# A change to a kernel

A Trainium2 kernel in raw Bass. Each change is traced through the code before it is run; then its result is given, and at the end why.

## The inputs

From the reference program:

~~~python
D_MODEL = 1024
BATCH = 1
SEQ = 512
DEPTH = 1
DEC_BATCH = 8
DEC_SEQ = 4
PAST_LEN = 256
PAGE_SIZE = 128
HEAD_DIM = 64
N_HEADS_FOX = 8
N_HEADS_DIL = 8
W_FOX = N_HEADS_FOX * HEAD_DIM
W_DIL = N_HEADS_DIL * HEAD_DIM
D_MIX = W_FOX + W_DIL
N_IN = 3 * W_FOX + 3 * W_DIL + N_HEADS_FOX
DIL_CONFIGS = ((128, 1), (512, 4), (2048, 16))
MAX_WINDOW = 2048
Q_BLOCK = 128
N_BUCKETS = 32
MAX_DISTANCE = 2048
N_KEYS = 128
N_EXPERTS = N_KEYS * N_KEYS
PEER_HEADS = 8
PEER_TOPK = 16
D_QUERY = 256
PEER_BLOCK = 256
RMS_EPS = 1e-6
FORGET_BIAS_INIT = 3.0
kernel_name = "hymba_fox_dilated_peer_step"
_drawn_inputs = setup_inputs
def setup_inputs(seed: int = 0) -> dict:
    key = jax.random.key(seed)
    ks = jax.random.split(key, 24)
    f32 = jnp.float32
    n_pages = PAST_LEN // PAGE_SIZE
    n_used = DEC_BATCH * n_pages
    n_pool = n_used + max(1, n_used // 4)
    win_buf = min(MAX_WINDOW, PAST_LEN)
    def nrm(k, shape, scale):
        return jax.random.normal(k, shape, f32) * scale
    return {
        "x_prompt": nrm(ks[0], (BATCH, SEQ, D_MODEL), 1.0),
        "x_sample": nrm(ks[1], (DEC_BATCH, DEC_SEQ, D_MODEL), 1.0),
        "cache_k_fox": nrm(ks[2], (DEPTH, n_pool, PAGE_SIZE, N_HEADS_FOX, HEAD_DIM), 1.0),
        "cache_v_fox": nrm(ks[3], (DEPTH, n_pool, PAGE_SIZE, N_HEADS_FOX, HEAD_DIM), 1.0),
        "cache_logf_fox": jax.nn.log_sigmoid(FORGET_BIAS_INIT + nrm(ks[4], (DEPTH, n_pool, PAGE_SIZE, N_HEADS_FOX), 1.0)),
        "cache_k_win": nrm(ks[5], (DEPTH, DEC_BATCH, win_buf, N_HEADS_DIL, HEAD_DIM), 1.0),
        "cache_v_win": nrm(ks[6], (DEPTH, DEC_BATCH, win_buf, N_HEADS_DIL, HEAD_DIM), 1.0),
        "page_table": jax.random.permutation(ks[7], n_pool)[:n_used].reshape(DEC_BATCH, n_pages).astype(jnp.int32),
        "g_attn": 1.0 + nrm(ks[8], (DEPTH, D_MODEL), 0.02),
        "w_in": nrm(ks[9], (DEPTH, D_MODEL, N_IN), D_MODEL ** -0.5),
        "b_fgate": FORGET_BIAS_INIT + nrm(ks[10], (DEPTH, N_HEADS_FOX), 0.1),
        "g_out_fox": 1.0 + nrm(ks[11], (DEPTH, W_FOX), 0.02),
        "g_out_dil": 1.0 + nrm(ks[12], (DEPTH, W_DIL), 0.02),
        "w_out": nrm(ks[13], (DEPTH, D_MIX, D_MODEL), D_MIX ** -0.5),
        "rel_bias": nrm(ks[14], (N_BUCKETS, N_HEADS_DIL), 0.5),
        "g_ffn": 1.0 + nrm(ks[15], (DEPTH, D_MODEL), 0.02),
        "w_query": nrm(ks[16], (DEPTH, D_MODEL, PEER_HEADS * D_QUERY), D_MODEL ** -0.5),
        "sub_keys": nrm(ks[17], (DEPTH, 2, N_KEYS, D_QUERY // 2), (D_QUERY // 2) ** -0.5),
        "u_experts": nrm(ks[18], (DEPTH, N_EXPERTS, D_MODEL), D_MODEL ** -0.5),
        "v_experts": nrm(ks[19], (DEPTH, N_EXPERTS, D_MODEL), (PEER_HEADS * PEER_TOPK) ** -0.5),
        "g_final": 1.0 + nrm(ks[20], (D_MODEL,), 0.02),
    }
def setup_inputs(seed=0):
    import zlib
    import numpy as np
    out = dict(_drawn_inputs(seed))
    spreads = {}
    factors = {'g_out_fox': 16.925, 'g_out_dil': 17.678, 'g_ffn': 30.288, 'g_final': 8.715}
    for name, (base, spread) in spreads.items():
        noise = np.random.default_rng([zlib.crc32(name.encode()), seed]).standard_normal(out[name].shape)
        drawn = base * np.exp(spread * noise) if base else spread * noise
        out[name] = jnp.asarray(drawn.astype(out[name].dtype))
    for name, factor in factors.items():
        out[name] = (out[name] * factor).astype(out[name].dtype)
    return out
~~~

## The kernel

This version passes the check below. Parts that the changes do not touch are left out, as marked.

~~~python
import math
import numpy as np
import concourse.bass as bass
from concourse import mybir
from contextlib import ExitStack
F32 = mybir.dt.float32
F32R = mybir.dt.float32r
U32 = mybir.dt.uint32
BF16 = mybir.dt.bfloat16
ACT = mybir.ActivationFunctionType
ALU = mybir.AluOpType
AX = mybir.AxisListType
P = 128
D = 1024
# ... lines 15 to 22 left out
HD, NH = 64, 8
# ... lines 24 to 28 left out
TOPK = 16
# ... lines 30 to 35 left out
GT = 4
NG = NK // GT
OWN = 32
DENSE = TD - OWN
OWN_GROUPS = P // OWN
OWN_SLOTS = TOPK // OWN_GROUPS
OWN_TILE = TT - 2
NSLOT = NH * TOPK
SG = P // NS
SR = NSLOT // SG
ROW = SG + 1
def rows(t):
    return P if t < TT - 1 else NS
def build(nc, A, O):
    ctx = ExitStack()
    persistent = ExitStack()
    def sem(name):
        return ctx.enter_context(nc.semaphore(name))
    def sb(stack, name, shape, dt=F32, side="left"):
        return stack.enter_context(nc.sbuf_tensor(name, shape, dt, side=side))
# ... lines 56 to 63 left out
    with ctx:
# ... lines 65 to 73 left out
        rows_done = sem("rows_done")
        tiles_done = sem("tiles_done")
        passed = sem("passed")
# ... lines 77 to 83 left out
        def settle(eng):
            eng.sem_inc(passed, 1)
        NORM_SEMS = ("cleared", "squared", "meaned", "rooted", "inverted", "rowed", "turned", "split_hi", "split_lo", "chain")
        def pipelined_norm(sems, source, row_of, slot_tiles, gain, stat, root, rtmp, sq, tp, hi, lo):
# ... lines 88 to 118 left out
            def row(dve, t):
# ... lines 120 to 134 left out
            def scaled_rows(dve):
                row(dve, 0)
                row(dve, 1)
# ... lines 138 to 141 left out
                for t in range(2, TT):
                    row(dve, t)
# ... lines 144 to 159 left out
            return dict(statistics=statistics, split_hi=half_split_hi, clear=clear, first_group=first_group,
                        scaled_rows=scaled_rows, turn=turn, mean=mean, invert=invert, row=row, split_lo=half_split_lo)
# ... lines 162 to 303 left out
        def keep_v(t, chunk, acc):
            if chunk == 0:
                nc.vector.tensor_tensor(gz[:, t], acc[:, 256:], bf[:], ALU.add)
            return nc.vector.tensor_copy(v[:, t, bass.ds(chunk * 256, 256)], acc[:, :256])
        v_loads, v_split_hi, v_split_first, v_evacuate, v_products, v_multiplied, v_kept = token_rows_product(
            proj, "pv", xhi, xlo, w_early, w_loaded, A["w_v"], V_WIDTHS, keep_v, v_acc)
        with ExitStack() as st:
# ... lines 311 to 322 left out
            def project_on_sync(sp):
# ... lines 324 to 331 left out
                sp.dma_start(tile_dram, bass.AP(bias_dram.tensor, NH * DIST + P - 1, [[DIST, NH], [-1, P], [1, SEQ]])).then_inc(tiles_done, 16)
# ... lines 333 to 420 left out
        with ExitStack() as st:
# ... lines 422 to 431 left out
            def values_on_scalar(act):
# ... lines 433 to 435 left out
                nc.scalar.activation(ge[:], ga[:], ACT.Exp, scale=-1.0).then_inc(f_act, 1)
# ... lines 437 to 497 left out
        ones = sb(paged, "ones", [P, HD])
# ... lines 499 to 518 left out
        with ExitStack() as st:
# ... lines 520 to 539 left out
            stg = [sem(f"a_stg{u}") for u in range(4)]
            s_mm, max_done, e_done, inverted, weighed, turned, kept_a, kept_v, pv_mm, o_hi, o_lo, summed, const_ld, const_ev = (
                sem("a_" + n) for n in ("s_mm", "max", "e", "inv", "weighed", "e_turned", "kept_a", "kept_v", "pv", "o_hi", "o_lo", "summed",
                                        "const_ld", "const_ev"))
            gO_ld, ones_set = sem("a_gO"), sem("a_ones")
# ... lines 545 to 550 left out
            v_out = sem("v_out")
            def attend_on_gpsimd(pool):
# ... lines 553 to 557 left out
                for b in range(DEC_B):
# ... lines 559 to 565 left out
                    new = bass.AP(logf_dram.tensor, SEQ + b * DEC_S, [[NT, NH], [0, DEC_S], [1, DEC_S]])
# ... lines 567 to 569 left out
                for g in range(DEC_B // GB):
                    for bi in range(GB):
                        rws = slice(NS * bi, NS * (bi + 1))
                        past = bass.AP(bias_dram.tensor, NH * DIST + SEQ - 1 - PAST, [[DIST, NH], [-1, DEC_S], [1, PAST]])
                        pool.dma_start(T[rws, 2 + g, :PAST], past).then_inc(sam["dil"], 16)
                        new = bass.AP(bias_dram.tensor, NH * DIST + SEQ - 1, [[DIST, NH], [-1, DEC_S], [1, DEC_S]])
                        c0 = PAST + DEC_S * (GB * g + bi)
                        pool.dma_start(T[rws, 2 + g, c0:c0 + DEC_S], new).then_inc(sam["dil"], 16)
                for bi in range(GB):
                    future = bass.AP(bias_dram.tensor, SEQ - 1, [[DIST, NH], [-1, DEC_S], [1, DEC_S]])
# ... lines 580 to 674 left out
            def attend_on_vector(dve):
                nc.vector.memset(ones[:], 1.0).then_inc(ones_set, 1)
                def maxima(s):
                    j, i = s // QB, s % QB
                    n = (i + 1) * P
                    for u in range(2):
# ... lines 681 to 686 left out
                        nc.vector.tensor_tensor_reduce(
                            out=E[:, s % RE, u, :n], in0=S[s % 2 * 2 + u][:, :n], in1=bias, scale=-1.0 / SCALE8, scalar=3.0e38,
# ... lines 689 to 719 left out
            def attend_on_scalar(act):
# ... lines 721 to 723 left out
                def exponentials(s):
                    n = (s % QB + 1) * P
                    for u in range(2):
                        act.wait_ge(max_done, 2 * s + u + 1)
                        nc.scalar.activation(E[:, s % RE, u, :n], E[:, s % RE, u, :n], ACT.Exp, bias=negm[:, s, u:u + 1], scale=-1.0,
                                             accum_out=den[:, s, u:u + 1]).then_inc(e_done, 1)
                def split_hi(j):
# ... lines 731 to 737 left out
                    nc.scalar.activation(mid_hi[:, j, :SEQ], OT[j % 2][:], ACT.Copy, scale=gO[:, j:j + 1]).then_inc(o_hi, 1)
# ... lines 739 to 775 left out
        vw = sb(persistent, "vw", [P, GT, D], side="right")
        w_out = vw[:].rearrange("p (u c) (k n) -> p u (c k) n", u=2, n=256)
        h_loaded = sem("h_loaded")
        w_out_loaded = [late_sem(f"w_out_ld{u}") for u in range(2)]
        with ExitStack() as st:
# ... lines 781 to 821 left out
            def _(dve):
# ... lines 823 to 842 left out
                def logits(i):
# ... lines 844 to 848 left out
                    nc.vector.tensor_tensor_reduce(
                        out=L[:, i % 2], in0=S[i % 2][:], in1=T[:, i], scale=-1.0 / SCALE8, scalar=3.0e38,
# ... lines 851 to 873 left out
            def _(act):
                for i in range(4):
# ... lines 876 to 878 left out
                    nc.scalar.activation(E[:, i % 2], L[:, i % 2], ACT.Exp, bias=negm[:, i:i + 1], scale=-1.0,
# ... lines 880 to 892 left out
            def _(pe):
# ... lines 894 to 913 left out
                for t in range(TT - 1):
                    for kind in range(2):
                        last = nc.tensor.matmul(stats[:, 2 * t + kind:2 * t + kind + 1], sqsum[:, kind, t * P:(t + 1) * P], ones[:, 0:1],
# ... lines 917 to 957 left out
        LOOK = ROW + GT
        eidx = sb(tables, "eidx", [P, SR, ROW], U32)
        sgate = sb(tables, "sgate", [P, SR, ROW])
        hid = sb(tables, "hid", [P, SR, ROW])
        coef = sb(tables, "coef", [P, SR, ROW])
        sample_idx = sb(tables, "sample_idx", [NS, NSLOT], U32)
        spread_idx = sb(tables, "spread_idx", [P, SR, 1], U32)
# ... lines 965 to 983 left out
        w_q_loaded = [sem(f"q_wld{u}") for u in range(2)]
        keys_loaded = sem("q_c")
        q_hi = sb(early, "qwhi", [P, 2, KD, P], F32R)
        q_lo = sb(early, "qwlo", [P, 2, KD, P], F32R)
        u_load = [sem(f"u_load{i}") for i in range(UR)]
        x2r_spread = sem("x2r_spread")
        u_hi, u_lo, h_mm, gelu_done, q_rest = (sem(n) for n in ("u_hi", "u_lo", "h_mm", "gelu_done", "q_rest"))
# ... lines 991 to 1082 left out
        def out_on_gpsimd(pool):
# ... lines 1084 to 1088 left out
            def row(t):
# ... lines 1090 to 1103 left out
            row(0)
            row(1)
            gained(CHUNKS - 1, 2)
            gained(CHUNKS - 1, 3)
            row(2)
            row(3)
            gained(CHUNKS - 1, 4)
            row(4)
# ... lines 1112 to 1208 left out
        ge_stored = [sem(f"ge_stored{i}") for i in range(2)]
# ... lines 1210 to 1223 left out
            for k in range(parts[0] * KD // 2, (parts[-1] + 1) * KD // 2):
                last = mm3(hp[i][:, :DENSE], uhi[:, i, k], ulo[:, i, k], x2hi[:, k, P:P + DENSE], x2lo[:, k, P:P + DENSE],
                           k == 0, k == KD - 1)
            if 1 in parts:
                last.then_inc(h_mm, 1)
        def store_hidden(sp, m, i):
            sp.wait_ge(gelu_done, m + 3)
            sp.dma_start(gelu_dram[:, bass.ds(m, 1)].rearrange("p i t -> p (i t)"), ge[:, i]).then_inc(ge_stored[i], 16)
        def hidden_gelu(act, m, i, store=True):
            act.wait_ge(h_mm, m + 3)
            act.wait_ge(ge_stored[i], (m - i) * 8 + 16)
            nc.scalar.activation(ge[:, i, :DENSE], hp[i][:, :DENSE], ACT.Gelu).then_inc(gelu_done, 1)
            if not store:
                return
            act.wait_ge(gelu_done, m + 3)
            act.dma_start(gelu_dram[:, bass.ds(m, 1)].rearrange("p i t -> p (i t)"), ge[:, i]).then_inc(ge_stored[i], 16)
        RT = 4
        QX, GX = 16, 8
        MIX = QX - 3
        NI = NCH // 2
        GTI = (NK - RT * NH - QX - GX) // NI
        G0 = RT * NH + QX
        assert G0 + GTI * NI + GX == NK and GTI % 2 == 0 and QX % 2 == 0 and GX % 2 == 0 and RT % 2 == 0
        table_prep = sem("table_prep")
        table_spread = sem("table_spread")
        TK = TT * TOPK
        far = ExitStack()
        gb = sb(far, "gathered", [P, ROW, D], side="right")
        buffers = [gb[:, b] for b in range(ROW)] + [vw[:, i] for i in range(GT)]
        gathered = [sem(f"gathered{b}") for b in range(LOOK)]
        LENT = 10
        EARLY = (5, 7, 8, 9, 9, 9)
        OWN_LINKS = (10, 12, 14, 16)
        FIRST_DOTS, BEFORE_TABLE, BEFORE_TURNS = 15, 3, 9
        TURN_DOTS = (22, 21, 22, 21, 22, 22)
        IN_TURNS = sum(TURN_DOTS)
        LAST_DOTS = SR * ROW - FIRST_DOTS - IN_TURNS
        TAIL = FIRST_DOTS + IN_TURNS
        assert len(TURN_DOTS) == NI and 0 < LAST_DOTS <= 3 * (GX - 3)
        names = ("tr", "trev", "cut", "oh", "dist", "first", "mm", "ev", "x2p", "tab", "dot", "act")
        gs = {n: sem("g_" + n) for n in names}
        u_table, v_table = A["u_rows"], A["v_experts"].rearrange("n p d -> (n p) d")
        def request(pool, n):
            row, b = divmod(n, ROW)
            if n == 0:
                pool.wait_ge(table_prep, 1)
            if n == SG:
# ... lines 1271 to 1278 stand in the diff
            nc.gpsimd.indirect_dma_start(buffers[to], None, u_table,
                                         bass.IndirectOffsetOnAxis(ap=eidx[:, row, b:b + 1], axis=0)).then_inc(gathered[to], 16)
        def users(to, upto):
            return [n for n in range(TAIL) if n % LOOK == to] + [TAIL + t for t in range(upto) if tail_buffer(t) == to]
        def last_fetch(pool, t):
            row, b = divmod(TAIL + t, ROW)
            to = tail_buffer(t)
            pool.wait_ge(gs["dot"], users(to, t)[-1] + 1)
            fetch(pool, to, row, b)
        def tail_buffer(t):
            free = sorted(range(ROW), key=lambda c: max(n for n in range(TAIL) if n % LOOK == c))
            return free[t % ROW]
        def multiply(dve, to, b, out):
            nc.vector.tensor_tensor_reduce(out=buffers[to], in0=buffers[to], in1=x2p[:, b // SG], scale=1.0, scalar=0.0,
                                           op0=ALU.mult, op1=ALU.add, accum_out=out).then_inc(gs["dot"], 1)
        def dot(dve, n):
            row, b = divmod(n, ROW)
            if n == SG:
                dve.wait_ge(gs["x2p"], 2)
            dve.wait_ge(gathered[n % LOOK], 16 * (n // LOOK + 1))
            multiply(dve, n % LOOK, b, hid[:, row, b:b + 1])
# ... lines 1300 to 1313 stand in the diff
            sc = sb(st, "sc", [P, 2, TT, NK])
            sc2 = sb(st, "sc2", [P, 2, TT, NK])
            V8 = sb(st, "V8", [P, 2, TT, TOPK])
            X8 = sb(st, "X8", [P, 2, TT, TOPK], U32)
            XF = sb(st, "XF", [P, 2, TOPK, TT], BF16)
            HK = TOPK // 2
            NC = HK * TOPK + HK
            cand = sb(st, "cand", [P, TT, NC])
            cand2 = sb(st, "cand2", [P, TT, NC])
            top = sb(st, "top", [P, TT, TOPK])
            ab = sb(st, "ab", [P, 3, TT, TOPK], U32)
            pos = ab[:, 0]
            abf = sb(st, "abf", [P, 3, TT, TOPK])
            rank = sb(st, "rank", [P, 2, TOPK, TT], BF16)
            ranks = sb(st, "ranks", [P, TOPK, TK], BF16)
            eq = sb(st, "eq", [P, 2, TOPK, TOPK, TT], BF16)
            pk = sb(st, "pk", [P, 2, TOPK, TT])
            sm = sb(st, "sm", [P, TT * NH])
            first = sb(st, "first", [P, TT * NH])
            with ExitStack() as scores:
                zp = ps(scores, "qzp", [P, 2, SEQ])
                sp_ = ps(scores, "qsp", [P, 8, NK])
                x2own = ps(scores, "x2own", [P, D])
            gate = ExitStack()
            gp = [ps(gate, f"ggp{i}", [P, 4, P]) for i in range(2)]
            x2p = ps(gate, "x2p", [P, 2, D])
            tp = gp[0][:].rearrange("p a n -> p (a n)")[:, :TD]
            wld = w_q_loaded
            names = ("hi", "lo", "mm", "ev", "smm", "sev", "read", "topk", "exin", "ex", "sum", "chain", "clr")
            qs = {n: sem("q_" + n) for n in names}
# ... lines 1344 to 1366 stand in the diff
                assert RT % UR == 0 and QX % UR == 0
                sp.wait_ge(fs["rowed"], OWN_TILE + 1)
                sp.wait_ge(po["out"], CHUNKS * TT)
                for g in range(OWN_GROUPS):
                    sp.dma_start(gb[g * OWN:(g + 1) * OWN, 0], scaled[mine, OWN_TILE - 1]).then_inc(own["x2"], 16)
                sp.wait_ge(fs["rowed"], TT)
                for g in range(1, SG):
                    sp.dma_start(x2r[NS * g:NS * (g + 1), 1], x2r[:NS, 1]).then_inc(x2r_spread, 16)
                sp.dma_start(slot_sum[:], A["slot_sum"]).then_inc(x2r_spread, 16)
                for j in range(NH - 1):
                    for u in range(2):
                        sp.wait_ge(qs["lo"], 2 * j + u + 3)
                        sp.dma_start(w[:, u], A["w_query"][2 * j + 2 + u]).then_inc(wld[u], 16)
                    for r in range(RT):
                        u_fetch(sp, RT * j + UR + r, r % UR)
                    if j:
                        own_spread(sp, j - 1)
                for e in range(QX + UR):
                    u_fetch(sp, RT * NH + e, e % UR)
                    if e == UR - 1:
                        own_spread(sp, NH - 2)
                    if e == LENT:
                        own_spread(sp, NH - 1)
                    if e == LENT + 1:
                        sp.wait_ge(table_prep, 2)
                        for g in range(SG):
                            cols = slice(g * SR, (g + 1) * SR)
                            sp.dma_start(spread_idx[NS * g:NS * (g + 1), :, 0], sample_idx[:, cols]).then_inc(table_spread, 16)
                    if e == QX:
                        sp.wait_ge(own["act"], 1)
                        for g in range(OWN_GROUPS):
                            sp.dma_start(own_act[mine, :, g * OWN_SLOTS:(g + 1) * OWN_SLOTS], own_hid[g * OWN:(g + 1) * OWN]).then_inc(own["back"], 16)
                    if e == QX + 2:
                        sp.wait_ge(table_prep, 3)
                        for g in range(SG):
                            cols = slice(g * SR, (g + 1) * SR)
                            sp.dma_start(spread_gate[NS * g:NS * (g + 1), :, 0], GG[:NS, TT - 1, cols]).then_inc(table_spread, 16)
            def route_on_gpsimd(pool):
                pool.sem_inc(qs["lo"], 4)
                nc.gpsimd.memset(ge[:, :, DENSE:], 1.0).then_inc(own["ones"], 1)
                def split(n, u):
# ... lines 1408 to 1427 stand in the diff
                for i, e in enumerate(range(LENT + 2, QX + 1)):
                    u_split_lo(pool, RT * NH + e, e % 2, e % UR)
                    for n in range(EARLY[i], EARLY[i + 1]):
                        request(pool, n)
            def route_on_scalar(act):
                act.sem_inc(qs["ev"], 1)
                act.sem_inc(qs["sev"], 1)
                act.sem_inc(gelu_done, 2)
                act.sem_inc(ge_stored[0], 16)
                act.sem_inc(ge_stored[1], 16)
                act.wait_ge(qs["clr"], 1)
                act.wait_ge(own["ones"], 1)
                def split(n, u, j):
                    act.wait_ge(wld[u], 16 * j + 16)
                    act.wait_ge(qs["mm"], n + 1)
                    nc.scalar.activation(whi[:, u], w[:, u], ACT.Copy).then_inc(qs["hi"], 1)
                def turn(j, last):
                    for u in range(2):
                        n = 2 * j + u
                        act.wait_ge(qs["mm"], n + 3)
                        act.wait_ge(qs["smm"], n + 1)
                        nc.scalar.activation(qT[:, u].rearrange("p (a b) -> p a b", a=2), zp[:, :, :HALF],
                                             ACT.Copy).then_inc(qs["ev"], 1)
                        u_split_hi(act, RT * j + 2 + u, u, (2 + u) % UR)
                        hidden_gelu(act, RT * j + u, u)
                        act.wait_ge(qs["smm"], n + 3)
                        act.wait_ge(qs["read"], j + 1)
                        nc.scalar.activation(sc[:, u, 0:TT - 1], sp_[:, 0:TT - 1], ACT.Copy)
                        nc.scalar.activation(sc[:NS, u, TT - 1], sp_[:NS, TT - 1], ACT.Copy).then_inc(qs["sev"], 1)
                        if not last:
                            split(n + 2, u, j + 1)
                    for i in range(2, RT):
                        u_split_hi(act, RT * j + 2 + i, i % 2, (2 + i) % UR)
                        hidden_gelu(act, RT * j + i, i % 2)
                act.sem_inc(qs["hi"], 2)
                for j in range(NH):
                    turn(j, j == NH - 1)
                    if j == 0:
                        act.wait_ge(own["x2"], 16 * OWN_GROUPS)
                        act.wait_ge(fs["split_lo"], 2 * TT)
                        nc.scalar.activation(x2own[:], gb[:, 0], ACT.Copy).then_inc(own["copied"], 1)
                for e in range(QX):
                    if e < QX - 1:
                        u_split_hi(act, RT * NH + e + 2, e % 2, (e + 2) % UR)
                    hidden_gelu(act, RT * NH + e, e % 2)
                    if e == 0:
                        act.wait_ge(qs["sev"], 2 * NH + 1)
                        act.wait_ge(x2r_spread, 16 * SG)
                        nc.scalar.activation(x2p[:, 0], x2r[:, 0], ACT.Copy).then_inc(gs["x2p"], 1)
                    if e == LENT + 1:
                        act.wait_ge(own["dot"], NH * OWN_SLOTS)
                        nc.scalar.activation(own_hid[:], own_hid[:], ACT.Gelu).then_inc(own["act"], 1)
# ... lines 1480 to 1511 left out
                        last = nc.tensor.matmul(sp_[:r, t], qT[:, u, t * P:t * P + r], keys[:, u],
                                                start=True, stop=True)
                    last.then_inc(qs["smm"], 1)
                pe.wait_ge(q_rest, 1)
                pe.wait_ge(po["out"], FINAL + TT - 1)
                pe.wait_ge(fs["split_lo"], 6)
                query_half(0, 0)
                pe.wait_ge(fs["split_lo"], 8)
                hidden_product(pe, 0, 0)
                pe.wait_ge(fs["split_lo"], 2 * TT)
                query_half(0, 1).then_inc(qs["mm"], 1)
                key_scores(0, 0)
                pe.wait_ge(q_rest, 2)
                query(1, 1)
                hidden_product(pe, 1, 1)
                key_scores(1, 1)
                for i in range(2, RT):
                    hidden_product(pe, i, i % 2)
                for j in range(1, NH):
                    for u in range(2):
                        query(2 * j + u, u)
                        hidden_product(pe, RT * j + u, u)
                        key_scores(2 * j + u, u)
                    for i in range(2, RT):
                        hidden_product(pe, RT * j + i, i % 2)
                for e in range(QX):
                    hidden_product(pe, RT * NH + e, e % 2)
                    if e >= MIX:
                        i = e - MIX
                        pe.wait_ge(qs["ev"], 2 * NH + 1)
                        pe.wait_ge(table_prep, (2, 2, 3)[i])
                        if i:
                            pe.wait_ge(gs["trev"], i)
                        for t in range(TDT):
                            last = nc.tensor.transpose(tp[:, t * P:(t + 1) * P], (I1, I2, GG)[i][:, t + 1], ident[:])
                        last.then_inc(gs["tr"], 1)
            def route_on_vector(dve):
                dve.wait_ge(own["x2"], 16 * OWN_GROUPS)
                nc.vector.memset(sc[:], 0.0).then_inc(qs["clr"], 1)
                dve.sem_inc(qs["read"], 1)
                dve.wait_ge(qs["c"], 32)
                nc.vector.tensor_copy(ranks[:], iota[:, 0:TOPK].unsqueeze(2).broadcast_to([P, TOPK, TK]))
                LINKS = 18
                ut = [(u, t) for u in range(2) for t in range(TT)]
                own_at = {link: n for n, link in enumerate(OWN_LINKS)}
                for j in range(NH):
                    links = [0]
# ... lines 1559 to 1566 stand in the diff
                        dve.wait_ge(qs["sev"], 2 * j + u + 2)
                    settle(dve)
                    for u, t in ut:
                        last = nc.vector.max(V8[:, u, t, 0:8], sc[:, u, t])
                    link(last)
                    for u, t in ut:
                        nc.vector.max_index(X8[:, u, t, 0:8], V8[:, u, t, 0:8], sc[:, u, t])
                        last = nc.vector.match_replace(sc2[:, u, t], V8[:, u, t, 0:8], sc[:, u, t], -3.0e38)
                    link(last)
                    dve.sem_inc(qs["read"], 1)
                    for u, t in ut:
                        last = nc.vector.max(V8[:, u, t, 8:16], sc2[:, u, t])
                    link(last)
                    for u, t in ut:
                        last = nc.vector.max_index(X8[:, u, t, 8:16], V8[:, u, t, 8:16], sc2[:, u, t])
                    link(last)
                    nc.vector.tensor_copy(XF[:].rearrange("p u a t -> p u t a"), X8[:])
                    nc.vector.tensor_tensor(cand[:, :, 0:HK * TOPK].rearrange("p t (a b) -> p t a b", b=TOPK),
                                            V8[:, 0, :, 0:HK].unsqueeze(3).broadcast_to([P, TT, HK, TOPK]),
                                            V8[:, 1].unsqueeze(2).broadcast_to([P, TT, HK, TOPK]), ALU.add)
                    link(nc.vector.tensor_tensor(cand[:, :, HK * TOPK:], V8[:, 0, :, HK:],
                                                 V8[:, 1, :, 0:1].broadcast_to([P, TT, HK]), ALU.add))
                    flat = [cand[:, t] for t in range(TT)]
                    for t in range(TT):
                        last = nc.vector.max(top[:, t, 0:8], flat[t])
                    link(last)
                    for t in range(TT):
                        nc.vector.max_index(pos[:, t, 0:8], top[:, t, 0:8], flat[t])
                        last = nc.vector.match_replace(cand2[:, t], top[:, t, 0:8], flat[t], -3.0e38)
                    link(last)
                    for t in range(TT):
                        last = nc.vector.max(top[:, t, 8:16], cand2[:, t])
                    link(last)
                    for t in range(TT):
                        last = nc.vector.max_index(pos[:, t, 8:16], top[:, t, 8:16], cand2[:, t])
                    link(last)
                    nc.vector.tensor_scalar(ab[:, 1], pos[:], 4, None, ALU.logical_shift_right)
                    link(nc.vector.tensor_scalar(ab[:, 2], pos[:], 15, None, ALU.bitwise_and))
                    link(nc.vector.tensor_copy(abf[:], ab[:]))
                    nc.vector.scalar_tensor_tensor(rank[:, 0].rearrange("p k t -> p t k"), abf[:, 0], float(HK - HK * TOPK),
                                                   abf[:, 1], ALU.add, ALU.max)
                    link(nc.vector.scalar_tensor_tensor(rank[:, 1].rearrange("p k t -> p t k"), abf[:, 0], float(HK * TOPK),
                                                        abf[:, 2], ALU.is_lt, ALU.mult))
                    sets = eq[:].rearrange("p u a k t -> p u a (k t)")
                    link(nc.vector.tensor_tensor(sets, ranks[:].unsqueeze(1).broadcast_to([P, 2, TOPK, TK]),
                                                 rank[:].rearrange("p u k t -> p u (k t)").unsqueeze(2).broadcast_to([P, 2, TOPK, TK]),
                                                 ALU.is_equal))
                    for u in range(2):
                        last = nc.vector.tensor_tensor(eq[:, u], eq[:, u], XF[:, u].unsqueeze(2).broadcast_to([P, TOPK, TOPK, TT]),
                                                       ALU.mult)
                    link(last)
                    for n in (8, 4, 2):
# ... lines 1619 to 1624 stand in the diff
                    nc.vector.tensor_copy(GG[:, :, slots], top[:])
                    nc.vector.tensor_copy(I1[:, :, slots], pk[:, 0].rearrange("p k t -> p t k"))
                    nc.vector.tensor_copy(I2[:, :, slots], pk[:, 1].rearrange("p k t -> p t k")).then_inc(qs["topk"], 1)
                heads = GG[:].rearrange("p t (h k) -> p (t h) k", k=TOPK)
                dve.wait_ge(qs["topk"], NH)
                nc.vector.tensor_copy(first[:].unsqueeze(2), heads[:, :, 0:1]).then_inc(qs["sum"], 1)
                dve.wait_ge(qs["sum"], 1)
                nc.vector.tensor_tensor(heads, heads, first[:].unsqueeze(2).broadcast_to([P, TT * NH, TOPK]),
                                        ALU.subtract).then_inc(qs["exin"], 1)
                nc.vector.scalar_tensor_tensor(eidx[:, :, 0:SG], I1[:, 0].rearrange("p (g k) -> p g k", k=SG), float(NK),
                                               I2[:, 0].rearrange("p (g k) -> p g k", k=SG), ALU.mult, ALU.add).then_inc(table_prep, 1)
                nc.vector.scalar_tensor_tensor(sample_idx[:], I1[:NS, TT - 1], float(NK), I2[:NS, TT - 1],
# ... lines 1637 to 1645 stand in the diff
                nc.vector.tensor_reduce(sm[:], heads, axis=AX.X, op=ALU.add).then_inc(qs["sum"], 1)
                dve.wait_ge(qs["sum"], 2)
                nc.vector.reciprocal(sm[:], sm[:]).then_inc(qs["sum"], 1)
                dve.wait_ge(qs["sum"], 3)
                nc.vector.tensor_tensor(heads, heads, sm[:].unsqueeze(2).broadcast_to([P, TT * NH, TOPK]), ALU.mult).then_inc(qs["sum"], 1)
                dve.wait_ge(gs["x2p"], 1)
                for n in range(BEFORE_TABLE):
                    dot(dve, n)
                dve.wait_ge(qs["sum"], 4)
                dve.wait_ge(own["back"], 16 * OWN_GROUPS)
                nc.vector.tensor_tensor(GG[mine, OWN_TILE], GG[mine, OWN_TILE], own_act[mine].rearrange("p h k -> p (h k)"), ALU.mult).then_inc(table_prep, 1)
                dve.wait_ge(table_prep, 3)
                nc.vector.tensor_copy(sgate[:, :, 0:SG], GG[:, 0].rearrange("p (g k) -> p g k", k=SG))
        early.close()
        RING, AHEAD = 4, 2
        with ExitStack() as st:
            oh = sb(st, "oh", [P, RING, 4, P])
            og = sb(st, "og", [P, RING, 4, P])
            gst = sb(st, "gst", [P, 2, NK, CH])
            chunkT = sb(st, "chunkT", [P, 2, 3, CH])
        pick.close()
        value = ExitStack()
        WIDE = 2 * GT
        assert WIDE == GX
        seam_gates = [sb(value, n, [P, GT, TD]) for n in ("hd", "gt")]
        ahi = sb(value, "ahi", [P, GT, TD], F32R)
        alo = sb(value, "alo", [P, GT, TD], F32R)
        acc_s = sb(value, "acc_s", [P, 2 * RING * 4 * P - 2 * GT * TD])
        vhi = sb(value, "vhi", [P, GT, D], F32R)
        vlo = sb(value, "vlo", [P, GT, D], F32R)
        MID, FREED, SEAM, UNUSED = 17024, 63552, 99904, 162112
        tile_bytes = TD * 4
        def gates_at(name, offset, tiles):
            return (nc.alloc_sbuf_tensor_at("hd_" + name, [P, tiles, TD], F32, offset=offset),
                    nc.alloc_sbuf_tensor_at("gt_" + name, [P, NCH, tiles, CH], F32, offset=offset + tiles * tile_bytes))
        kept = nc.alloc_sbuf_tensor_at("hd_kept", [P, GT, TD], F32, offset=UNUSED)
        gates = {"seam": (seam_gates[0], seam_gates[1][:].rearrange("p i t -> p (i t)").rearrange("p (c i t) -> p c i t", c=NCH, i=GT)),
                 "narrow": (kept, nc.alloc_sbuf_tensor_at("gt_narrow", [P, NCH, GT, CH], F32, offset=FREED)),
                 "mid": gates_at("mid", MID, WIDE), "freed": gates_at("freed", FREED, WIDE)}
        after_gates = 2 * WIDE * tile_bytes
        more_v = [nc.alloc_sbuf_tensor_at(f"more_v{i}", [P, D], F32,
                                          offset=(MID, FREED)[i // 2] + after_gates + i % 2 * D * 4) for i in range(GT)]
        vld = [sem(f"x_vld{i}") for i in range(GT)]
        more_vld = [sem(f"x_more_vld{i}") for i in range(GT)]
        gld = {n: sem("x_gld_" + n) for n in ("seam", "freed", "mid")}
        row_landed = [sem(f"x_row{b}") for b in range(ROW)]
        names = ("a", "ahi", "alo", "vhi", "vlo", "vmm", "s0", "s1", "gates", "coef")
        xs = {n: sem("x_" + n) for n in names}
        def tile_at(n):
            return (n + NK - WIDE) % NK
        def v_place(m):
# ... lines 1697 to 1699 left out
            return vw[:, i], vld[i], 16 * ((g + 1) // 2 + 1)
        def load_v(sp, m):
            to, landed, _ = v_place(m)
            sp.dma_start(to, A["v_experts"][tile_at(m)]).then_inc(landed, 16)
# ... lines 1704 to 1722 left out
        def fetch_v_row(pool, r, b):
            if r == 0:
                pool.wait_ge(gs["dot"], users(b, LAST_DOTS)[-1] + 1)
            elif b < SG:
# ... lines 1727 to 1729 left out
            settle(pool)
            nc.gpsimd.indirect_dma_start(gb[:, b], None, v_table,
                                         bass.IndirectOffsetOnAxis(ap=eidx[:, r, b:b + 1], axis=0)).then_inc(row_landed[b], 16)
# ... lines 1733 to 1756 left out
        stored = [sem(f"g_stored{u}") for u in range(2)]
# ... lines 1758 to 1792 left out
        def gate_on_gpsimd(pool):
            pool.wait_ge(gs["trev"], 3)
            def cut(j, u, first=False):
# ... lines 1796 to 1799 left out
                nc.gpsimd.tensor_copy(chunkT[:, u], slotT[:, :, bass.ds((2 * j + u) * CH, CH)]).then_inc(gs["cut"], 1)
# ... lines 1801 to 1823 left out
            for b in sorted(range(ROW), key=lambda c: users(c, LAST_DOTS)[-1]):
                fetch_v_row(pool, 0, b)
        def gate_on_vector(dve):
# ... lines 1827 to 1838 left out
            def turn(pair, half, last):
# ... lines 1840 to 1842 left out
                for i in range(GTI):
                    while built < N2 * (i + 1) // GTI + AHEAD:
                        if built < N2:
                            build_one_hots(j, built)
                        elif not (last and half):
# ... lines 1848 to 1850 left out
                    while at < here * (i + 1) // GTI:
                        dot(dve, first + at)
                        at += 1
            for n in range(BEFORE_TABLE, BEFORE_TURNS):
                dot(dve, n)
# ... lines 1856 to 1859 left out
            for n in range(BEFORE_TURNS, FIRST_DOTS):
                dot(dve, n)
            over_turns(dve, turn)
            def last_dots(first, upto):
                for t in range(first, min(upto, LAST_DOTS)):
                    row, b = divmod(TAIL + t, ROW)
                    to = tail_buffer(t)
                    dve.wait_ge(gathered[to], 16 * len(users(to, t + 1)))
                    multiply(dve, to, b, hid[:, row, b:b + 1])
# ... lines 1869 to 1889 left out
        def gate_on_scalar(act):
# ... lines 1891 to 1894 left out
            def first_one_hot(j, i):
# ... lines 1896 to 1898 left out
                for k in range(4):
                    last = nc.scalar.activation(oh[:, i % RING, k], iota[:], ACT.Abs, scale=-1.0,
# ... lines 1901 to 1903 left out
                nc.scalar.activation(oh[:, i % RING], oh[:, i % RING], ACT.Relu, scale=-1.0, bias=1.0).then_inc(gs["first"], 1)
            first_one_hot(0, 1)
            def turn(pair, half, last):
# ... lines 1907 to 1915 left out
                def group(i):
# ... lines 1917 to 1926 left out
                    elif i % 2 and not (last and half):
# ... lines 1928 to 1931 left out
            for where in ("seam", "narrow"):
                nc.scalar.activation(gates[where][0][:, :, DENSE:], ge[:, 0, DENSE:].unsqueeze(1).broadcast_to([P, GT, OWN]), ACT.Copy)
# ... lines 1934 to 1944 left out
            act.wait_ge(gs["dot"], SR * ROW)
            nc.scalar.activation(hid[:], hid[:], ACT.Gelu).then_inc(gs["act"], 1)
        def gate_on_sync(sp):
# ... lines 1948 to 1955 left out
            for e in range(UR, GX):
                u_fetch(sp, NK - GX + e, e % UR)
                if e == UR + 1:
                    sp.wait_ge(gs["dot"], TAIL)
# ... lines 1960 to 1972 left out
        with ExitStack() as st:
            va = {t: ps(st, f"va{t}", [P, 2, SEQ]) for t in (1, 0, 2)}
            acc0 = ps(st, "acc0", [P, D])
            ns = {n: sem("n_" + n) for n in ("ld", "set", "tile", "sample", "first", "sum", "sq", "part", "mean", "root", "inv", "y", "y3", "chain", "out", "gain")}
# ... lines 1977 to 2036 left out
            def final_on_scalar(act):
# ... lines 2038 to 2045 left out
                def scale(t, g, gains, cols=slice(0, D)):
# ... lines 2047 to 2049 left out
                    nc.scalar.activation(h[:rows(t), t, cols], gained[:rows(t), t, cols], ACT.Copy, scale=ssq[:rows(t), n:n + 1]).then_inc(ns["y"], 1)
# ... lines 2051 to 2060 left out
                scale(0, 0, 1)
                scale(1, 0, 2)
# ... lines 2063 to 2069 left out
                scale(2, 1, 4)
                scale(TT - 1, 1, 3)
# ... lines 2072 to 2074 left out
                scale(LAST, 2, 6, halves[1])
            def final_on_sync(sp):
                for t, n in ((0, 1), (1, 2), (2, 3), (TT - 1, 4)):
                    sp.wait_ge(ns["y"], n)
                    to = O["y_sample"] if t == TT - 1 else O["y_prompt"][t * P:(t + 1) * P]
                    sp.dma_start(to, h[:rows(t), t]).then_inc(ns["out"], 16)
# ... lines 2081 to 2099 left out
            def value_on_scalar(act):
                act.wait_ge(gs["dot"], SR * ROW)
# ... lines 2102 to 2106 left out
            def value_on_vector(dve):
                nc.vector.memset(ssq[:], 1.0).then_inc(ns["set"], 1)
                def add_expert(n):
                    r, c = divmod(n, ROW)
# ... lines 2111 to 2113 left out
                    if c < SG:
                        dve.wait_ge(xs["s0"], r * SG + c + 1)
                        nc.vector.scalar_tensor_tensor(acc0[:], gb[:, c], coef[:, r, c:c + 1], acc0[:],
                                                       ALU.mult, ALU.add).then_inc(xs["s0"], 1)
                    else:
                        dve.wait_ge(xs["s1"], r + 1)
                        nc.vector.scalar_tensor_tensor(acc_s[:], gb[:, c], coef[:, r, c:c + 1], acc_s[:],
                                                       ALU.mult, ALU.add).then_inc(xs["s1"], 1)
                at = 0
                for m in range(GT, NK):
                    weigh(dve, m)
                    rest_of_v(dve, m)
                    while at < min(SR * ROW, SR * ROW * (m - GT) // (NK - 2 * GT)):
# ... lines 2127 to 2129 left out
                assert at == SR * ROW
            def value_on_gpsimd(pool):
                for r in range(1, SR):
                    for b in range(ROW):
                        fetch_v_row(pool, r, b)
            def value_on_tensor(pe):
# ... lines 2136 to 2149 left out
                pe.wait_ge(gs["dot"], SR * ROW)
# ... lines 2151 to 2215 left out
def bias_row_constants():
# ... lines 2217 to 2220 left out
    back = dist >= 0
    out[bucket(np.maximum(dist, 0))[back], np.arange(DIST)[back]] = 1.0
    out[NBK] = np.where(count > 0, np.log(np.maximum(count, 1)), NEG)
    out[NBK + 1] = np.where(back, 0.0, NEG)
# ... lines 2225 to 2228 left out
def causal_constants():
    later = np.where(np.arange(P)[None, :] > np.arange(P)[:, None], np.float32(NEG), np.float32(0.0))
    return np.concatenate([np.zeros_like(later), later], axis=1)
# ... lines 2232 to 2238 left out
def kernel(**inputs):
# ... lines 2240 to 2278 left out
    for name in ("kf", "vf", "kw", "vw"):
# ... lines 2280 to 2282 left out
    A = {k[3:]: nc.dram_tensor(k, a.shape, mybir.dt.from_np(a.dtype), kind="ExternalInput").ap() for k, a in arrays.items()}
    O = {k: nc.dram_tensor("out_" + k, shape, F32, kind="ExternalOutput").ap() for k, shape in outs.items()}
# ... lines 2285 to 2293 left out
~~~

## The check

Each version is built for the chip and then run in the instruction-level simulator with its race detector on. The run must end, and the outputs must be finite and agree with the reference within bounds. A version can fail by a data race, a semaphore race, a deadlock, NaN or inf, wrong values, a read of memory that it has not written, or a refusal by the build. The simulator fills memory that was never written with NaN and refuses most reads of bytes that still belong to an earlier tile. The race detector takes semaphore waits and drains, with what follows from them, as order. Queue order serves between TensorE's matmuls and transposes, except in the row-tile case below; on another engine it does not order a compute instruction's write after an earlier compute instruction's read, whatever the distance. It also counts as data races, when nothing orders them, two engines on one PSUM bank and 32-partition quadrant, reads included; two matmuls from different row tiles of one tiling mode into one bank and quadrant; and two Pool instructions in which different Q7 cores both read or both write the same 16 partitions, the cores being counted from each operand's start partition. A wait on an engine's compute instruction covers its earlier compute instructions. Most reads of SBUF or PSUM bytes last written under another tensor's name are refused, padding included.

## Change 1, to the kernel above

~~~diff
--- before.py
+++ after.py
@@ -1271,8 +1271,8 @@
                 pool.wait_ge(gs["tab"], 1)
             if n >= LOOK:
                 pool.wait_ge(gs["dot"], n - LOOK + 1)
-            elif n >= ROW or OWN_SLOTS > GT:
-                pool.wait_ge(own["dot"], NH * OWN_SLOTS)
+            elif n:
+                pool.wait_ge(own["dot"], (NH - (n < ROW)) * OWN_SLOTS)
             fetch(pool, n % LOOK, row, b)
         def fetch(pool, to, row, b):
             settle(pool)
@@ -1300,14 +1300,15 @@
         def split_lo(dve, m, i, r):
             dve.wait_ge(u_hi, m + 1)
             nc.vector.tensor_tensor(ulo[:, i], uw[:, r], uhi[:, i].bitcast(F32), ALU.subtract).then_inc(u_lo, 1)
-        own = {n: sem("own_" + n) for n in ("x2", "copied", "ones", "picked", "index", "row", "dot", "act", "back")}
-        own_buffers = [vw[:, i] for i in range(GT)] + [gb[:, b] for b in range(1, ROW)]
+        own = {n: sem("own_" + n) for n in ("x2", "copied", "ones", "picked", "index", "dot", "act", "back")}
+        own_row = [sem(f"own_row{i}") for i in range(2)]
+        own_buffers = [[gb[:, b] for b in range(1, ROW)], [vw[:, i] for i in range(GT)]]
         mine = slice(P - OWN, P)
         with ExitStack() as st:
             w = w_q
             whi, wlo = q_hi, q_lo
             own_stage = sb(st, "own_stage", [P, TOPK], U32)
-            own_index = sb(st, "own_index", [P, OWN_SLOTS], U32)
+            own_index = sb(st, "own_index", [P, 2, OWN_SLOTS], U32)
             own_hid = sb(st, "own_hid", [P, NH, OWN_SLOTS])
             own_act = sb(st, "own_act", [P, NH, TOPK])
             qT = sb(st, "qT", [P, 2, NT])
@@ -1344,23 +1345,24 @@
             qs["c"] = keys_loaded
             def own_spread(sp, j):
                 sp.wait_ge(own["picked"], j + 1)
-                if j:
-                    sp.wait_ge(own["dot"], j * OWN_SLOTS)
+                if j >= 2:
+                    sp.wait_ge(own["dot"], (j - 1) * OWN_SLOTS)
                 for g in range(OWN_GROUPS):
-                    sp.dma_start(own_index[g * OWN:(g + 1) * OWN, :], own_stage[mine, g * OWN_SLOTS:(g + 1) * OWN_SLOTS]).then_inc(own["index"], 16)
-            def own_fetch(pool, j):
-                pool.wait_ge(own["index"], 16 * OWN_GROUPS * (j + 1))
-                if j:
-                    pool.wait_ge(own["dot"], j * OWN_SLOTS)
-                else:
-                    pool.wait_ge(own["copied"], 1)
-                for n in range(OWN_SLOTS):
-                    settle(pool)
-                    nc.gpsimd.indirect_dma_start(own_buffers[n], None, u_table,
-                                                 bass.IndirectOffsetOnAxis(ap=own_index[:, n:n + 1], axis=0)).then_inc(own["row"], 16)
+                    sp.dma_start(own_index[g * OWN:(g + 1) * OWN, j % 2], own_stage[mine, g * OWN_SLOTS:(g + 1) * OWN_SLOTS]).then_inc(own["index"], 16)
+            def own_fetch(pool, j, n):
+                if n == 0:
+                    pool.wait_ge(own["index"], 16 * OWN_GROUPS * (j + 1))
+                    if j >= 2:
+                        pool.wait_ge(own["dot"], (j - 1) * OWN_SLOTS)
+                    elif j == 0:
+                        pool.wait_ge(own["copied"], 1)
+                settle(pool)
+                nc.gpsimd.indirect_dma_start(own_buffers[j % 2][n], None, u_table,
+                                             bass.IndirectOffsetOnAxis(ap=own_index[:, j % 2, n:n + 1], axis=0)).then_inc(own_row[j % 2], 16)
             def own_dot(dve, j, n):
-                dve.wait_ge(own["row"], 16 * OWN_SLOTS * (j + 1))
-                nc.vector.tensor_tensor_reduce(out=own_buffers[n], in0=own_buffers[n], in1=x2own[:], scale=1.0, scalar=0.0,
+                dve.wait_ge(own_row[j % 2], 16 * OWN_SLOTS * (j // 2 + 1))
+                to = own_buffers[j % 2][n]
+                nc.vector.tensor_tensor_reduce(out=to, in0=to, in1=x2own[:], scale=1.0, scalar=0.0,
                                                op0=ALU.mult, op1=ALU.add, accum_out=own_hid[:, j, n:n + 1]).then_inc(own["dot"], 1)
             def route_on_sync(sp):
                 sp.dma_start(iota[:], A["iota"]).then_inc(qs["c"], 16)
@@ -1408,20 +1410,24 @@
                     pool.wait_ge(qs["hi"], n + 1)
                     nc.gpsimd.tensor_tensor(wlo[:, u], w[:, u], whi[:, u].bitcast(F32), ALU.subtract).then_inc(qs["lo"], 1)
                 def turn(j, last):
-                    if j >= 2:
-                        own_fetch(pool, j - 2)
                     for u in range(2):
                         u_split_lo(pool, RT * j + 2 + u, u, (2 + u) % UR)
+                        if j >= 2:
+                            own_fetch(pool, j - 2, u)
                         if not last:
                             split(2 * j + 2 + u, u)
                     for i in range(2, RT):
                         u_split_lo(pool, RT * j + 2 + i, i % 2, (2 + i) % UR)
+                        if j >= 2:
+                            own_fetch(pool, j - 2, i)
                 for j in range(NH):
                     turn(j, j == NH - 1)
-                own_fetch(pool, NH - 2)
                 for e in range(2, LENT):
                     u_split_lo(pool, RT * NH + e, e % 2, e % UR)
-                own_fetch(pool, NH - 1)
+                    if e < 2 + OWN_SLOTS:
+                        own_fetch(pool, NH - 2, e - 2)
+                for n in range(OWN_SLOTS):
+                    own_fetch(pool, NH - 1, n)
                 for n in range(EARLY[0]):
                     request(pool, n)
                 pool.wait_ge(u_lo, RT * NH + LENT + 1 + 3)
@@ -1559,8 +1565,8 @@
                     def link(ins):
                         links[0] += 1
                         ins.then_inc(qs["chain"], 1)
-                        if j and links[0] in own_at:
-                            own_dot(dve, j - 1, own_at[links[0]])
+                        if j >= 2 and links[0] in own_at:
+                            own_dot(dve, j - 2, own_at[links[0]])
                         dve.wait_ge(qs["chain"], j * LINKS + links[0])
                         settle(dve)
                     for u in range(2):
@@ -1619,6 +1625,8 @@
                         link(nc.vector.tensor_tensor(sets[:, :, 0:n], sets[:, :, 0:n], sets[:, :, n:2 * n], ALU.add))
                     link(nc.vector.tensor_tensor(pk[:].rearrange("p u k t -> p u (k t)"), sets[:, :, 0], sets[:, :, 1], ALU.add))
                     assert links[0] == LINKS, links[0]
+                    if j:
+                        dve.wait_ge(own["index"], 16 * OWN_GROUPS * j)
                     nc.vector.scalar_tensor_tensor(own_stage[mine], pk[mine, 0, :, OWN_TILE], float(NK), pk[mine, 1, :, OWN_TILE],
                                                    ALU.mult, ALU.add).then_inc(own["picked"], 1)
                     slots = slice(j * TOPK, (j + 1) * TOPK)
@@ -1637,9 +1645,11 @@
                                                ALU.mult, ALU.add).then_inc(table_prep, 1)
                 dve.wait_ge(u_lo, RT * NH + LENT - 1 + 3)
                 for u in range(2):
+                    for n in range(u * OWN_SLOTS // 2, (u + 1) * OWN_SLOTS // 2):
+                        own_dot(dve, NH - 2, n)
                     split_lo(dve, RT * NH + LENT + u, (LENT + u) % 2, (LENT + u) % UR)
-                    for n in range(u * OWN_SLOTS // 2, (u + 1) * OWN_SLOTS // 2):
-                        own_dot(dve, NH - 1, n)
+                for n in range(OWN_SLOTS):
+                    own_dot(dve, NH - 1, n)
                 dve.wait_ge(table_spread, 16 * SG)
                 nc.vector.tensor_copy(eidx[:, :, SG:], spread_idx[:]).then_inc(gs["tab"], 1)
                 dve.wait_ge(qs["ex"], 1)
~~~

### Trace

1. Hunks in order.
- `request`: the guard for n in 1..8 becomes `own["dot"]` >= 28 for n < ROW and 32 for n >= ROW.
- Own names: `own["row"]` becomes two semaphores `own_row`. `own_buffers` becomes two sets, gb[1..4] for even heads and vw[0..3] for odd heads. `own_index` becomes [P, 2, 4].
- `own_spread`, `own_fetch`, `own_dot`: parity indices, with dot waits two heads back; `own_fetch` issues one slot per call.
- Pool `turn` and its tail: fetches are interleaved with `u_split_lo`.
- `link`: dots of head j-2 instead of j-1.
- DVE head end: new wait on `own["index"]` before `own_stage` is written.
- DVE tail: dots of head 6 around the two splits, then dots of head 7.

2. Constants: TOPK=16 and OWN_GROUPS=128/32=4 give OWN_SLOTS=4. NS is 32 (8 samples by 4 tokens), so SG=4, SR=128/4=32, ROW=5, LOOK=9. Thus `buffers` is gb[0..4] then vw[0..3], and each own set holds exactly four rows. `own_index` grows by 16 bytes a partition. The spread's destination `own_index[g*OWN:(g+1)*OWN, j % 2]` is [32,4], matching its source. The offset operand `own_index[:, j % 2, n:n+1]` is [P,1], the same form as `eidx[:, row, b:b+1]`.

3. Does each head's dot run once and in order? `if j >= 2 and links[0] in own_at` runs heads 0..5 during heads 2..7, at links 10, 12, 14 and 16. The tail runs n=0,1 of head 6, a split, n=2,3 of head 6, a split, then head 7. That is 24+4+4=32 increments in head order, so `own["dot"] >= 4k` means heads below k are done. The scalar engine's `NH * OWN_SLOTS` is still met.

4. Can `own_row` be met by the wrong increments? Head 0 waits own_row[0] >= 64, head 2 >= 128, head 6 >= 64*(3+1)=256; head 1 waits own_row[1] >= 64 and head 7 >= 256. Fetch j for j >= 2 first waits dot >= (j-1)*4, meaning head j-2's dots are done, and those waited for the whole earlier count. The warning in the Trainium skill's "DMA: Bandwidth & Descriptors", that two transfers in flight sharing a semaphore can fill each other's count, applies only within one head here, and there all 64 are awaited.

5. Can `own["index"]` be met early, now that spreads no longer wait for the immediately preceding head's dots? Spread j waits `picked` >= j+1. Head j's pick comes after `dve.wait_ge(own["index"], 16 * OWN_GROUPS * j)`, so spreads 0..j-1 have fully landed before spread j is issued. Head 1 waits 64, head 4 waits 256, head 7 waits 448. Pool's 64*(j+1) is therefore exact. The same wait also closes the write of `own_stage` over the preceding spread's reads.

6. Is `own_index` overwritten under a gather? Spread 2 uses slot 0 and waits dot >= 4, head 0 done. Spread 7 uses slot 1 and waits 24, heads 0..5 done. Each dot waited for its gather's completion, so that gather has finished with its offsets. Closed by `if j >= 2` in `own_spread`.

7. Are the row buffers free?
- Fetch 2 into gb[1..4] waits dot >= 4, fetch 3 into vw waits 8, fetch 6 waits 20, fetch 7 waits 24. Each is the end of the previous user of that parity.
- Fetch 0 waits `own["copied"]`. That follows the scalar engine's `fs["split_lo"]` 2*TT and `own["x2"]`, whose DMA came after `po["out"]` CHUNKS*TT.
- Fetch 1 has no wait beyond index, but the same Pool queue has already passed the copied wait in fetch 0. So the vw bytes under `w_out` are past the output product.
- gb[1..4] are written earlier than before. Their former tenants are not printed; a finished norm split and head 0's complete routing both lie before the first gather.

8. Does `request` reuse gb safely? n=1..4 target gb[1..4], last used by head 6, and (8-1)*4=28 is exactly that head's end. n=5..8 target vw, last used by head 7, and wait 32. n=0 targets gb[0], read by the copy into `x2own`, which `copied` covers. From n=9 the `gs["dot"]` wait holds.

9. Does the steady state deadlock? Take turn 4.
- Pool's fetch 2 waits index 192, i.e. spread 2, which sync issues at the end of its iteration 3 after `picked` 3. It also waits dot 4. Both follow DVE head 2, whose dots need fetch 0 from Pool turn 2.
- DVE head 4 first needs fetch 2 at link 10. Pool turn 4 reaches all four slots using tiles 18..21, and sync iteration 4 loads those before `own_spread(sp, 3)`.
- Sync iteration 4 starts after spread 2, and it needs no part of head 4.
- The scalar turn 4 needs `read` >= 5, given inside DVE head 3.
- The new wait at head 4's end needs spread 3, at the end of sync iteration 4. Its slot reuse reaches tile 19, split in Pool turn 4 at u=1. Its dot wait of 8 is met in head 3.
No cycle.

10. Start and end. Head 1's wait of 64 needs spread 0 in sync iteration 1. Head 7's wait of 448 needs spread 6 at `e == UR - 1`, whose reused tile is at most 31, split in Pool turn 7. The gathers in Pool turn 7 need only spread 5 and dot 16. Spread 6 waits dot 20, given in head 6. The body of `u_fetch` is left out; its call sites are unchanged.

11. Tail. Pool does tiles 34..37 with fetch 6 slots 0..3, then 38..41, then fetch 7, which waits index 512. Sync issues spread 7 at e=10 after tile 42's load, with `picked` 8 and dot 24 both given by DVE head 7. DVE waits u_lo >= 44, which is tile 41 with the offset of 2 implied by Pool's 46 for tile 43. By then fetch 6 has been issued. Head 6's dots do not depend on fetch 7, and the splits of tiles 42 and 43 follow. Pool, after fetch 7, stops at request n=1 for 28, then at n=4 for `gs["tab"]`. DVE raises that after head 7's dots and `table_spread`, which sync sends at e=11. Pool has already issued fetch 7, so both waits release.

12. PSUM. Once `scores` closes, x2p may lie over `x2own`. The printed write to x2p[:, 0] waits `sev` 17. In declaration order that half falls on `sp_`'s banks, not on `x2own`'s. The write of the second half is left out, so its guard is not judged; the total of 32 dots it could wait for is unchanged. `x2own` is written once before `copied`, and every dot follows a gather issued after that.

13. Neighbours on DVE. `own_dot` works on its own row in place and accumulates into a distinct `own_hid[:, j, n]`, so adjacent dots share only reads. The tail splits touch `ulo`, separate from the dots. Moving head 6's dots before the split removes no wait: `split_lo` still has its own `u_hi`.

14. Weighing: no fault survives. The riskiest new access is the gather into gb[1..4] by even heads, later overwritten by requests 1..4. It is closed by `(NH - (n < ROW)) * OWN_SLOTS` on one side and the `copied` wait on the other. The remaining doubt lies in unseen tenants of those bytes and in the omitted x2p write. The forecast is a pass.

Verdict before the run: it passes the check (chance of passing: 85 in 100).

### Result

The version passed the check. It also gave the right result on a Trainium2 chip.

## Why change 1 passed

A near version failed with a semaphore race:

~~~text
SemaphoreRace: DVE (I-17153) waits for semaphore $170 own_row >= 64, which can be met by Pool (I-4272) (incremented it to 16), Pool (I-4280) (incremented it to 32), Pool (I-4288) (incremented it to 48), Pool (I-4294) (incremented it to 64) and also by Pool (I-4280) (incremented it to 32), Pool (I-4288) (incremented it to 48), Pool (I-4294) (incremented it to 64), Pool (I-4301) (incremented it to 80): on hardware the wait may pass after either.
~~~

From that version to this one:

~~~diff
--- before.py
+++ after.py
@@ -1301,5 +1301,6 @@
             dve.wait_ge(u_hi, m + 1)
             nc.vector.tensor_tensor(ulo[:, i], uw[:, r], uhi[:, i].bitcast(F32), ALU.subtract).then_inc(u_lo, 1)
-        own = {n: sem("own_" + n) for n in ("x2", "copied", "ones", "picked", "index", "row", "dot", "act", "back")}
+        own = {n: sem("own_" + n) for n in ("x2", "copied", "ones", "picked", "index", "dot", "act", "back")}
+        own_row = [sem(f"own_row{i}") for i in range(2)]
         own_buffers = [[gb[:, b] for b in range(1, ROW)], [vw[:, i] for i in range(GT)]]
         mine = slice(P - OWN, P)
@@ -1358,7 +1359,7 @@
                 settle(pool)
                 nc.gpsimd.indirect_dma_start(own_buffers[j % 2][n], None, u_table,
-                                             bass.IndirectOffsetOnAxis(ap=own_index[:, j % 2, n:n + 1], axis=0)).then_inc(own["row"], 16)
+                                             bass.IndirectOffsetOnAxis(ap=own_index[:, j % 2, n:n + 1], axis=0)).then_inc(own_row[j % 2], 16)
             def own_dot(dve, j, n):
-                dve.wait_ge(own["row"], 16 * OWN_SLOTS * (j + 1))
+                dve.wait_ge(own_row[j % 2], 16 * OWN_SLOTS * (j // 2 + 1))
                 to = own_buffers[j % 2][n]
                 nc.vector.tensor_tensor_reduce(out=to, in0=to, in1=x2own[:], scale=1.0, scalar=0.0,
~~~

The change lets gathers for two heads be in flight at once: `own_fetch` waits only for `own["dot"]` >= `(j - 1) * OWN_SLOTS`, the dots up to head j-2. The easiest place to break was therefore the count that tells `own_dot` its rows have landed.

The near version kept one semaphore: `.then_inc(own["row"], 16)` and `dve.wait_ge(own["row"], 16 * OWN_SLOTS * (j + 1))`. For head 0 that is >= 64. Its message lists the four Pool gathers I-4272, I-4280, I-4288 and I-4294, or the last three with I-4301. I-4301 is likely head 1's first gather, which waits for none of head 0's dots. The sum of 64 could be reached while I-4272 was still landing.

Here `own_row[j % 2]` splits the counts. Head 1 increments the other semaphore, and head 2, the next user of the first, is issued only after `pool.wait_ge(own["dot"], (j - 1) * OWN_SLOTS)`, which is 4: head 0's dots, each of which waited for the full 64. So `16 * OWN_SLOTS * (j // 2 + 1)` has one set of increments that can meet it.

The deciding rule is the message's own, that a wait must not be reachable by different increments. The Trainium skill's "DMA: Bandwidth & Descriptors" page supports it: one semaphore per in-flight slot, not one per stream.

The trace in hindsight. The forecast was right. Step 4 decided it: parity semaphores, thresholds 64, 128 and 256, and the dot wait that keeps two heads of one parity apart; the near version's message confirms that risk. One detail of step 9 is false: sync iteration 4 does not load all of tiles 18..21. The loop over `range(NH - 1)` ends at tile 27+UR and the next loop starts at tile 32, so UR is 4; `u_fetch(sp, RT * j + UR + r, r % UR)` then loads 20..23 in iteration 4, and 18 and 19 came in iteration 3. All four tiles are still loaded before `own_spread(sp, 3)`, so the step's conclusion stands. Recounted: 24+4+4=32 dots, 28 and 32 in `request`, index waits 64, 256 and 448, tile 41 at `u_lo` 44.

Steps 7, 10 and 12 rested partly on left-out lines: former tenants of gb[1..4], the body of `u_fetch`, and the second x2p write. The pass settles these for the simulator, and the chip run gave the right result.

To carry over. When a change lets the next group of DMAs start before the previous group's completion count has been awaited, and a wait still counts the previous group alone, check that the two groups do not increment the same semaphore, and that a group reusing one is issued only after the earlier full count was awaited.
